# A change to a kernel

A Trainium2 kernel in Tile for eight cores. Each change is traced through the code before it is run; then its result is given, and at the end why.

## The inputs

From the reference program:

~~~python
D_MODEL = 2048
BATCH = 1
SEQ = 256
DEPTH = 2
GRID_W = 64
CTX_LEN = 256
D_MIX = D_MODEL
SGU_WIDTH = D_MIX // 2
SGU_GROUPS = 8
SGU_GROUP_DIM = SGU_WIDTH // SGU_GROUPS
CHUNK = 128
ATTN_WIDTH = D_MIX - SGU_WIDTH
HEAD_DIM = 128
N_Q_HEADS = ATTN_WIDTH // HEAD_DIM
N_KV_HEADS = 2
KV_WIDTH = N_KV_HEADS * HEAD_DIM
Q_BLOCK = 128
ROPE_THETA = 10000.0
EPS = 1e-6
SPLIT_POINTS = (
    SGU_WIDTH,
    2 * SGU_WIDTH,
    3 * SGU_WIDTH,
    3 * SGU_WIDTH + ATTN_WIDTH,
    3 * SGU_WIDTH + ATTN_WIDTH + KV_WIDTH,
    3 * SGU_WIDTH + ATTN_WIDTH + 2 * KV_WIDTH,
)
KV_START = SPLIT_POINTS[3]
KV_END = SPLIT_POINTS[5]
D_IN = SPLIT_POINTS[5] + ATTN_WIDTH
kernel_name = "hybrid_sgu_gqa_prefix_dit_block"
_drawn_inputs = setup_float32
def setup_float32(seed: int = 0) -> dict:
    key = jax.random.key(0)
    ks = jax.random.split(key, 16)
    f32 = jnp.float32
    nrm = lambda k, shape: jax.random.normal(k, shape, f32)
    return {
        "x": nrm(ks[0], (BATCH, SEQ, D_MODEL)),
        "c": nrm(ks[1], (BATCH, D_MODEL)),
        "ctx": nrm(ks[2], (BATCH, CTX_LEN, D_MODEL)),
        "c_ctx": nrm(ks[3], (D_MODEL,)),
        "norm_w": 1.0 + 0.02 * nrm(ks[4], (DEPTH, D_MODEL)),
        "w_mod": 0.5 * D_MODEL ** -0.5 * nrm(ks[5], (DEPTH, D_MODEL, 3 * D_MODEL)),
        "b_mod": 0.01 * nrm(ks[6], (DEPTH, 3 * D_MODEL)),
        "w_in": D_MODEL ** -0.5 * nrm(ks[7], (DEPTH, D_MODEL, D_IN)),
        "w_sgu": CHUNK ** -0.5 * nrm(ks[8], (DEPTH, SGU_GROUPS, CHUNK, CHUNK)),
        "b_sgu": 1.0 + 0.02 * nrm(ks[9], (DEPTH, SGU_GROUPS, CHUNK)),
        "v_norm_w": 1.0 + 0.02 * nrm(ks[10], (DEPTH, SGU_GROUPS, SGU_GROUP_DIM)),
        "q_norm_w": 1.0 + 0.02 * nrm(ks[11], (DEPTH, HEAD_DIM)),
        "k_norm_w": 1.0 + 0.02 * nrm(ks[12], (DEPTH, HEAD_DIM)),
        "w_out": D_MIX ** -0.5 * nrm(ks[13], (DEPTH, D_MIX, D_MODEL)),
    }
def setup_float32(seed=0):
    import zlib
    import numpy as np
    out = dict(_drawn_inputs(seed))
    spreads = {}
    factors = {'ctx': 5.516,
     'norm_w': 8.0,
     'b_mod': 6.729,
     'b_sgu': 8.0,
     'v_norm_w': 8.0,
     'q_norm_w': 8.0,
     'k_norm_w': 8.0}
    for name, (base, spread) in spreads.items():
        noise = np.random.default_rng([zlib.crc32(name.encode()), seed]).standard_normal(out[name].shape)
        drawn = base * np.exp(spread * noise) if base else spread * noise
        out[name] = __import__('jax').numpy.asarray(drawn.astype(out[name].dtype))
    for name, factor in factors.items():
        out[name] = (out[name] * factor).astype(out[name].dtype)
    return out
def setup_inputs():
    return {k: jnp.asarray(v).astype(jnp.bfloat16) for k, v in setup_float32(0).items()}
~~~

## The kernel

This version passes the check below.

~~~python
import numpy as np
from concourse import mybir
import concourse.bass as bass
from concourse.masks import make_identity
BF = mybir.dt.bfloat16
F32 = mybir.dt.float32
ACT = mybir.ActivationFunctionType
ALU = mybir.AluOpType
GROUPS = [list(range(8))]
D = 2048
KT = 16
EPS = 1e-6
X, C = 0, 1
KC = 516
def input_shard_spec():
    return {}
def _rope_consts():
    rows = 256 // 64
    row_id = np.repeat(np.arange(rows), 64)
    col_id = np.tile(np.arange(64), rows)
    inv = 10000.0 ** (-np.arange(0, 64, 2, dtype=np.float32) / 64)
    ar = row_id.astype(np.float32)[:, None] * inv[None]
    ac = col_id.astype(np.float32)[:, None] * inv[None]
    ang = np.concatenate([ar, ar, ac, ac], axis=-1).astype(np.float32)
    cos, sin = np.cos(ang).astype(np.float32), np.sin(ang).astype(np.float32)
    d = np.arange(128)
    first = (d % 64) < 32
    sign = np.where(first, -1.0, 1.0).astype(np.float32)
    swap = np.where(first, d + 32, d - 32)
    rot = np.zeros((128, 128), np.float32)
    rot[swap, d] = sign
    q = np.concatenate([cos.T, sin.T, rot], axis=1).astype(np.float32)
    tc_ = cos.reshape(2, 128, 128).transpose(1, 0, 2).reshape(128, 256)
    ts_ = (sin * sign[None]).reshape(2, 128, 128).transpose(1, 0, 2).reshape(128, 256)
    kt = np.zeros((8, 128, KC), np.float32)
    for r in range(8):
        isk = (r % 4) < 2
        rope = isk and r < 4
        kt[r, :, 0:256] = tc_ if rope else 1.0
        kt[r, :, 256:512] = ts_ if rope else 0.0
        kt[r, :, 512:514] = -0.5 if isk else 0.0
        kt[r, :, 514] = 128.0 ** 0.5 if isk else 0.0
        kt[r, :, 515] = 0.0 if isk else 1.0
    return q, kt.reshape(1024, KC)
def kernel(tc, ins, outs):
    nc = tc.nc
    out = outs[0]
    x_d, ctx_d = ins["x"][0], ins["ctx"][0]
    w_in, w_out, w_mod = ins["w_in"], ins["w_out"], ins["w_mod"]
    sp = nc.sync.partition_id()
    def reg(e, hi, eng=None):
        return (eng or nc.sync).snap(e).with_bounds(min_val=0, max_val=hi)
    off_f = reg(sp * 256, 1792)
    rr = reg(sp, 7)
    off_r = reg(sp * 128, 896)
    off = dict(u=off_r, v=off_r + 1024, za=off_r + 2048, q=off_r + 3072, zb=off_r + 4608,
               kv=reg(4096 + 128 * (sp % 4), 4480))
    pe_off = reg((nc.tensor.partition_id() // 4) * 4096, 4096, nc.tensor)
    dve_g = reg(nc.vector.partition_id() // 4, 1, nc.vector)
    qc_np, kc_np = _rope_consts()
    qc_d = nc.inline_tensor(qc_np)
    kc_d = nc.inline_tensor(kc_np)
    pools = []
    def pool_of(fn, **kw):
        p = fn(**kw)
        pools.append(p)
        return p.__enter__()
    sb = pool_of(tc.sbuf_pool, name="sb", bufs=1)
    ps = pool_of(tc.psum_pool, name="ps", bufs=1)
    def big(name, shape=(128, 256)):
        return ps.tile(list(shape), F32, name=name, tag="big", bufs=3)
    def aux(name, shape, dt=F32, tag="aux", bufs=2):
        return ps.tile(shape, dt, name=name, tag=tag, bufs=bufs)
    def tmp(name, shape, dt=F32, bufs=2, tag=None):
        return sb.tile(shape, dt, name=name, tag=tag or name, bufs=bufs)
    def rsqrt(dst, src, n):
        w = src.shape[-1]
        e = tmp("eps", [128, 4], bufs=4)
        nc.vector.tensor_scalar(e[:, 0:w], src, n * EPS, None, ALU.add)
        nc.gpsimd.tensor_tensor(dst, e[:, 0:w], mhalf[:, 0:w], op=ALU.pow)
    flow, gates = [], []
    def load(dst, src, window=3):
        ins_ = nc.sync.dma_start(out=dst, in_=src)
        for g in gates + flow[-window:][:1] * (len(flow) >= window):
            tc.add_manual_dep(ins_.ins, g.ins.name,
                              mybir.DependencyInfo(mybir.DependencyClass.Sync, mybir.DependencyReason.DATA),
                              reason="load order")
        gates.clear()
        flow.append(ins_)
    ident = sb.tile([128, 128], BF, name="ident")
    make_identity(nc, ident[:])
    mhalf = sb.tile([128, 8], F32, name="mhalf")
    nc.vector.memset(mhalf[:], -0.5)
    junk = sb.tile([128, 1], F32, name="junk")
    rows = sb.tile([32, 128], BF, name="rows")
    rows2 = sb.tile([20, 128], BF, name="rows2")
    ones = sb.tile([128, 8], BF, name="ones")
    nc.vector.memset(ones[:], 1.0)
    identf = sb.tile([128, 128], F32, name="identf")
    nc.gpsimd.tensor_copy(identf[:], ident[:])
    identD = sb.tile([128, 128], F32, name="identD")
    nc.vector.tensor_scalar(identD[:], ident[:], float(D) ** 0.5, None, ALU.mult)
    def wmod_load(l, part, tag, bufs):
        wv = w_mod[l].rearrange("(k p) c -> p k c", p=128)
        t = sb.tile([128, KT, 256], BF, name=f"wm{l}_{part}", tag=tag, bufs=bufs)
        for k0 in (0, 8):
            load(t[:, k0:k0 + 8, :], wv[:, k0:k0 + 8, bass.ds(off_f + part * D, 256)])
        return t
    def win_load(l, which):
        wv = w_in[l].rearrange("(k p) c -> p k c", p=128)
        w = sb.tile([128, KT, 128], BF, name=f"w{which}{l}", tag="w" + {"u1": "u0", "q1": "q0", "kv1": "kv0", "v1": "v0"}.get(f"{which}{l}", f"{which}{l}"))
        for k0 in (0, 8):
            load(w[:, k0:k0 + 8, :], wv[:, k0:k0 + 8, bass.ds(off[which], 128)])
        return w
    def wout_load(l):
        wo = sb.tile([128, KT, 256], BF, name=f"wo{l}", tag=("wo", "wm")[l], bufs=(1, 3)[l])
        wv = w_out[l].rearrange("(k p) c -> p k c", p=128)
        for k0 in (0, 8):
            load(wo[:, k0:k0 + 8, :], wv[:, k0:k0 + 8, bass.ds(off_f, 256)])
        return wo
    bm = ins["b_mod"].rearrange("l (a f) -> (l a) f", a=3)
    nc.scalar.dma_start(out=rows[0:16, :], in_=ins["c"][0].rearrange("(k p) -> k p", p=128))
    nc.scalar.dma_start(out=rows[16:32, :], in_=ins["c_ctx"].rearrange("(k p) -> k p", p=128))
    wm0 = [sb.tile([128, KT, 256], BF, name=f"wm0_{part}", tag="wm", bufs=3) for part in range(2)]
    def wmod_half(l, part, t, k0):
        wv = w_mod[l].rearrange("(k p) c -> p k c", p=128)
        load(t[:, k0:k0 + 8, :], wv[:, k0:k0 + 8, bass.ds(off_f + part * D, 256)])
    xloc = sb.tile([128, 4, 256], BF, name="xloc")
    for part, src in ((X, x_d), (C, ctx_d)):
        nc.sync.dma_start(out=xloc[:, 2 * part:2 * part + 2, :],
                          in_=src.rearrange("(i p) c -> p i c", p=128)[:, :, bass.ds(off_f, 256)])
    wmod_half(0, 0, wm0[0], 0)
    wmod_half(0, 0, wm0[0], 8)
    wmod_half(0, 1, wm0[1], 0)
    nc.scalar.dma_start(out=rows2[18:20, :], in_=ins["q_norm_w"][:, :])
    nc.sync.dma_start(out=rows2[0:12, :], in_=bm[:, bass.ds(off_f, 256)].rearrange("a (t p) -> a t p", p=128))
    nc.sync.dma_start(out=rows2[12:16, :], in_=ins["norm_w"][:, bass.ds(off_f, 256)].rearrange("a (t p) -> a t p", p=128))
    nc.sync.dma_start(out=rows2[16:18, :], in_=ins["v_norm_w"][:, bass.ds(rr, 1), :])
    W = [{}, {}]
    kc = sb.tile([128, KC], F32, name="kc")
    nc.sync.dma_start(out=kc[:], in_=kc_d[bass.ds(off_r, 128), :])
    wkb = sb.tile([128, 2, 128], BF, name="wkb")
    qc = sb.tile([128, 640], F32, name="qc")
    wsg = sb.tile([128, 2, 128], BF, name="wsg")
    bsg = sb.tile([128, 2, 128], BF, name="bsg")
    cosT, sinT, rotM = qc[:, 0:256], qc[:, 256:512], qc[:, 512:640]
    cosK, sinK = kc[:, 0:256], kc[:, 256:512]
    def rbuf(name, shape, dt=BF):
        return sb.tile(shape, dt, name=name)
    ssA0 = rbuf("ssA0", [128, 8, 4], F32)
    ssA1 = [rbuf(f"ssA1{p}", [128, 8, 2], F32) for p in range(2)]
    hA = [rbuf(f"hA{l}", [128, 2 - l, 8, 512]) for l in range(2)]
    kvR = rbuf("kvR", [128, 8, 256])
    kvA = [rbuf(f"kvA{l}", [128, 8, 256]) for l in range(2)]
    mixA = [rbuf(f"mixA{p}", [128, 2, 8, 256]) for p in range(2)]
    mixB = rbuf("mixB", [128, 2, 8, 256])
    oA = [rbuf(f"oA{tt}", [128, 8, 256]) for tt in range(2)]
    shared = ([ssA0[:], ssA1[0][:], ssA1[1][:]] + [hA[0][:, 0], hA[0][:, 1], hA[1][:, 0], kvR[:]] +
              [kvA[0][:], kvA[1][:]] + [m[:, t] for m in (*mixA, mixB) for t in range(2)] + [oA[0][:], oA[1][:]])
    with tc.collective(replica_groups=GROUPS, shared_outs=shared, sems=len(shared)) as cc:
        nsem = [0]
        def bcast(dst, src, **kw):
            s = cc.sems[nsem[0]]
            nsem[0] += 1
            cc.remote_dma_broadcast_einops(dst, src, remote_sem=s, **(kw or dict(repeat="R p f -> S p R f")))
            cc.wait_inc(s, 16, acquire=[dst])
        ET = mybir.EngineType
        region = tc.manual_schedule(engines={ET.PE, ET.DVE, ET.Activation, ET.Pool})
        region.__enter__()
        ssl = sb.tile([128, 4], F32, name="ssl0")
        for tt in range(4):
            sq = tmp("sqx", [128, 256], BF)
            if tt % 2:
                nc.scalar.activation(sq[:], xloc[:, tt, :], ACT.Square, accum_out=ssl[:, tt:tt + 1])
            else:
                nc.vector.scalar_tensor_tensor(sq[:], xloc[:, tt, :], 1.0, xloc[:, tt, :], ALU.mult, ALU.mult,
                                               accum_out=ssl[:, tt:tt + 1])
        bcast(ssA0[:], ssl[:])
        gates.append(cc.last_trigger)
        wmod_half(0, 1, wm0[1], 8)
        W[0]["u"] = win_load(0, "u")
        wkv0 = sb.tile([128, KT, 128], BF, name="wkv0", tag="wkv0")
        wv_ = w_in[0].rearrange("(k p) c -> p k c", p=128)
        load(wkv0[:, 0:8, :], wv_[:, 0:8, bass.ds(off["kv"], 128)])
        svec = sb.tile([128, 64], F32, name="svec")
        rT = aux("rT", [128, 32], BF)
        nc.tensor.transpose(rT[:], rows[:], ident[0:32, 0:32])
        nc.vector.tensor_copy(svec[:, 0:32], rT[:])
        th_c = sb.tile([128, 32], F32, name="th_c")
        nc.scalar.activation(th_c[:], svec[:, 0:32], ACT.Tanh, scale=0.5)
        scf = sb.tile([128, 32], F32, name="scf")
        nc.vector.tensor_scalar(th_c[:], th_c[:], 1.0, 0.5, ALU.add, ALU.mult)
        nc.vector.tensor_tensor(scf[:], th_c[:], svec[:, 0:32], op=ALU.mult)
        sc = sb.tile([128, 2, 2, KT], BF, name="sc")
        nc.vector.tensor_copy(sc[:, 0].rearrange("p a b -> p (a b)"), scf[:])
        nc.vector.tensor_tensor(sc[:, 1].rearrange("p a b -> p (a b)"), scf[:],
                                sc[:, 0].rearrange("p a b -> p (a b)"), op=ALU.subtract)
        mod = [sb.tile([128, 6, 2], F32, name=f"mod{l}") for l in range(2)]
        def mod_mm(l, part, wm):
            pm = aux(f"pm{l}_{part}", [128, 2, 2, 2])
            for t in range(2):
                for k in range(KT):
                    nc.tensor.matmul(pm[:, t], lhsT=wm[:, k, t * 128:(t + 1) * 128],
                                     rhs=sc[:, :, :, k], start=(k == 0), stop=(k == KT - 1))
            return pm
        def mod_sum(pm):
            m = tmp("msum", [128, 2, 2])
            nc.vector.tensor_reduce(out=m[:], in_=pm[:].rearrange("p t s c -> p t c s"), axis=mybir.AxisListType.X,
                                    op=ALU.add)
            return m
        def mod_fin(l, part, pm):
            m, s = mod_sum(pm), 2 * part
            nc.vector.tensor_tensor(mod[l][:, s:s + 2, :], m[:],
                                    svec[:, 32 + 6 * l + s:32 + 6 * l + s + 2].unsqueeze(2).to_broadcast([128, 2, 2]),
                                    op=ALU.add)
        def a_fin(l, pm):
            m = mod_sum(pm)
            for t in range(2):
                nc.vector.tensor_scalar(a_loc[l][:, t, :], m[:, t, :], svec[:, 44 + 2 * l + t:45 + 2 * l + t],
                                        b1[:, 2 * l + t:2 * l + t + 1], ALU.mult, ALU.add)
        def mod_calc(l, part, wm):
            mod_fin(l, part, mod_mm(l, part, wm))
        a_loc = [sb.tile([128, 2, 2], F32, name=f"a_loc{l}") for l in range(2)]
        def gate_bc(l, part):
            g = sb.tile([128, 256], F32, name=f"g_bc{l}{part}", tag=f"g_bc{part}")
            pg = aux(f"pg{l}{part}", [128, 256])
            for t in range(2):
                nc.tensor.matmul(pg[:, t * 128:t * 128 + 128],
                                 lhsT=mod[l][:, 4 + t, part:part + 1].to_broadcast([128, 128]),
                                 rhs=identf[:], start=True, stop=True)
            nc.scalar.activation(g[:], pg[:], ACT.Copy)
            return g
        def local_h(l, part, pts):
            hl = sb.tile([128, 2, 256], BF, name=f"hl{l}{part}", tag=f"hl{part}")
            for t in range(2):
                a_s, sh_s = a_loc[l][:, t, part:part + 1], mod[l][:, t, part:part + 1]
                if t == 0:
                    nc.vector.tensor_scalar(hl[:, t, :], pts[t], a_s, sh_s, ALU.mult, ALU.add)
                else:
                    last[0] = nc.scalar.activation(hl[:, t, :], pts[t], ACT.Identity, bias=sh_s, scale=a_s)
            return hl
        def send_h(l, part, pts):
            hl = local_h(l, part, pts)
            bcast(hA[l][:, part], hl[:].rearrange("p t f -> p (t f)"))
            return hl
        last = [None]
        def token_r(ssA, n):
            st = tmp("st", [128, 4])
            nc.vector.tensor_reduce(out=st[:, 0:n], in_=ssA[:].rearrange("p r i -> p i r"), axis=mybir.AxisListType.X,
                                    op=ALU.add)
            r = tmp("r_tok", [128, 4])
            rsqrt(r[:, 0:n], st[:, 0:n], D)
            return r
        def warm(n):
            wps = aux("wps", [128, 512], tag="S", bufs=2)
            for _ in range(n):
                nc.tensor.matmul(wps[:], lhsT=ident[:], rhs=xloc[:, 0:2, :], start=True, stop=True)
        def h0_mm(part):
            px = [big(f"px{part}")[:], aux(f"py{part}", [128, 256], tag="S", bufs=2)[:]]
            for i in range(2):
                tt = 2 * part + i
                dhi = tmp("dhi", [128, 128], BF)
                dlo = tmp("dlo", [128, 128], BF)
                nc.vector.tensor_scalar(dhi[:], identD[:], r0[:, tt:tt + 1], None, ALU.mult)
                nc.vector.scalar_tensor_tensor(dlo[:], identD[:], r0[:, tt:tt + 1], dhi[:], ALU.mult, ALU.subtract)
                for t in range(2):
                    for s, dd in enumerate((dhi, dlo)):
                        nc.tensor.matmul(px[t][:, i * 128:i * 128 + 128], lhsT=xloc[:, tt, t * 128:t * 128 + 128],
                                         rhs=dd[:], start=(s == 0), stop=(s == 1))
            return px
        pm0 = mod_mm(0, 0, wm0[0])
        r0 = token_r(ssA0, 4)
        px = h0_mm(C)
        rT2 = aux("rT2", [128, 20], BF)
        nc.tensor.transpose(rT2[:], rows2[:], ident[0:20, 0:20])
        nc.vector.tensor_copy(svec[:, 32:52], rT2[:])
        b1 = sb.tile([128, 4], F32, name="b1")
        for l in range(2):
            nc.vector.scalar_tensor_tensor(b1[:, 2 * l:2 * l + 2], svec[:, 34 + 6 * l:36 + 6 * l], 1.0,
                                           svec[:, 44 + 2 * l:46 + 2 * l], ALU.add, ALU.mult)
        mod_fin(0, 0, pm0)
        a_fin(0, mod_mm(0, 1, wm0[1]))
        send_h(0, C, px)
        gates.append(cc.last_trigger)
        send_h(0, X, h0_mm(X))
        W[0]["kv"] = wkv0
        load(wkv0[:, 8:16, :], wv_[:, 8:16, bass.ds(off["kv"], 128)])
        for l in range(2):
            nc.sync.dma_start(out=wkb[:, l, :], in_=ins["k_norm_w"][l].partition_broadcast(128))
        W[0]["q"] = win_load(0, "q")
        load(qc[:], qc_d[:, :])
        W[0]["v"] = win_load(0, "v")
        for l in range(2):
            nc.sync.dma_start(out=bsg[:, l, :],
                              in_=ins["b_sgu"][l, bass.ds(rr, 1), :].rearrange("g p -> (g p)").partition_broadcast(128))
            nc.sync.dma_start(out=wsg[:, l, :],
                              in_=ins["w_sgu"][l, bass.ds(rr, 1)].rearrange("g p q -> (g p) q"))
        W[0]["za"] = win_load(0, "za")
        W[0]["zb"] = win_load(0, "zb")
        wouts = [wout_load(0)]
        wm0g = wmod_load(0, 2, "wm", 3)
        cosW = sb.tile([128, 2, 2, 128], F32, name="cosW")
        sinW = sb.tile([128, 2, 2, 128], F32, name="sinW")
        wsgT = sb.tile([128, 2, 128], BF, name="wsgT")
        rotW = sb.tile([128, 2, 128], BF, name="rotW")
        def prep_k(l):
            wk = tmp("wkE", [128, 128], bufs=1)
            nc.gpsimd.tensor_scalar(wk[:], wkb[:, l, :], kc[:, 514:515], kc[:, 515:516], ALU.mult, ALU.add)
            w4 = wk[:].rearrange("p (a h d) -> p a h d", a=2, h=2)
            for i in range(2):
                nc.gpsimd.tensor_tensor(cosW[:, l, i, :], cosK[:, i * 128:i * 128 + 128], wk[:], op=ALU.mult)
                s4 = sinK[:, i * 128:i * 128 + 128].rearrange("p (a h d) -> p a h d", a=2, h=2)
                o4 = sinW[:, l, i, :].rearrange("p (a h d) -> p a h d", a=2, h=2)
                for h in range(2):
                    nc.gpsimd.tensor_tensor(o4[:, :, h, :], s4[:, :, h, :], w4[:, :, 1 - h, :], op=ALU.mult)
        def prep_q():
            for l in range(2):
                nc.gpsimd.tensor_scalar(rotW[:, l, :], rotM, svec[:, 50 + l:51 + l], None, ALU.mult)
        def prep_s():
            pw = aux("pw", [128, 2, 128], BF)
            for i in range(2):
                nc.tensor.transpose(pw[:, i, :], wsg[:, i, :], ident[:])
            nc.vector.tensor_copy(wsgT[:], pw[:])
        def feat(l, which, part, mid=None):
            p = big(f"p{which}")
            for k in range(KT):
                if mid and k == 8:
                    mid()
                nc.tensor.matmul(p[:], lhsT=W[l][which][:, k, :],
                                 rhs=hA[l][:, part, k // 2, (k % 2) * 256:(k % 2) * 256 + 256],
                                 start=(k == 0), stop=(k == KT - 1))
            return p
        def u_part(l, part):
            p = feat(l, "u", part)
            gu = tmp("gu", [128, 256])
            nc.scalar.activation(gu[:], p[:], ACT.Gelu_apprx_tanh)
            return gu
        def v_part(l, part, gu, mid=None):
            p = big("pv")
            for i in range(2):
                if mid and i:
                    mid()
                for k in range(KT):
                    nc.tensor.matmul(p[:, i * 128:i * 128 + 128],
                                     lhsT=hA[l][:, part, k // 2, (k % 2) * 256 + i * 128:(k % 2) * 256 + i * 128 + 128],
                                     rhs=W[l]["v"][:, k, :], start=(k == 0), stop=(k == KT - 1))
            gv = tmp("gv", [128, 256])
            nc.scalar.activation(gv[:], p[:], ACT.Gelu_apprx_tanh)
            yield
            ssv = tmp("ssv", [128, 2])
            sqv = tmp("sqv", [128, 128])
            for i in range(2):
                nc.vector.scalar_tensor_tensor(sqv[:], gv[:, i * 128:i * 128 + 128], 1.0, gv[:, i * 128:i * 128 + 128],
                                               ALU.mult, ALU.mult, accum_out=ssv[:, i:i + 1])
            rv = tmp("rv", [128, 2])
            rsqrt(rv[:], ssv[:], 128)
            yield
            vn = tmp("vn", [128, 256], BF)
            for i in range(2):
                nc.vector.tensor_scalar(vn[:, i * 128:i * 128 + 128], gv[:, i * 128:i * 128 + 128],
                                        rv[:, i:i + 1], 128.0 ** 0.5, ALU.mult, ALU.mult)
            yield
            spt = aux("spt", [128, 256])
            for i in range(2):
                nc.tensor.matmul(spt[:, i * 128:i * 128 + 128], lhsT=vn[:, i * 128:i * 128 + 128],
                                 rhs=wsgT[:, l, :], start=True, stop=True)
            s = tmp("s", [128, 256])
            nc.vector.scalar_tensor_tensor(s[:].rearrange("p (c q) -> p c q", c=2),
                                           spt[:].rearrange("p (c q) -> p c q", c=2), svec[:, 48 + l:49 + l],
                                           bsg[:, l, :].unsqueeze(1).to_broadcast([128, 2, 128]), ALU.mult, ALU.add)
            us = tmp("us", [128, 256])
            nc.gpsimd.tensor_tensor(us[:], (gu[0] if isinstance(gu, list) else gu)[:], s[:], op=ALU.mult)
            yield us
        def kv_partial(part, hl):
            for i in range(2):
                pp = big("pkp", (128, 512))
                for t in range(2):
                    nc.tensor.matmul(pp[:], lhsT=hl[:, t, i * 128:i * 128 + 128], rhs=wkvr[:, t, :],
                                     start=(t == 0), stop=(t == 1))
                o = kvp[:, 4 * part:4 * part + 4, i * 128:i * 128 + 128]
                src = pp[:].rearrange("p (q c) -> p q c", q=4)
                if i == 0 or part == X:
                    nc.scalar.activation(o, src, ACT.Copy)
                else:
                    last[0] = nc.vector.tensor_copy(o, src)
        def kv_sum():
            p = big("pk1")
            for s in range(8):
                nc.tensor.matmul(p[:], lhsT=ident[:], rhs=kvR[:, s, :], start=(s == 0), stop=(s == 7))
            return p
        def kv_part(l):
            p = big("pk")
            hf = hA[l][:].rearrange("p a r f -> p (a r f)")
            for i in range(2):
                for k in range(KT):
                    nc.tensor.matmul(p[:, i * 128:i * 128 + 128],
                                     lhsT=hf[:, bass.ds(pe_off + (k * 256 + i * 128), 128)],
                                     rhs=W[l]["kv"][:, k, :], start=(k == 0), stop=(k == KT - 1))
            return p
        def kv_fin(l, p):
            ssk = tmp("ssk", [128, 2])
            sqk = tmp("sqk", [128, 128])
            for i in range(2):
                nc.scalar.activation(sqk[:], p[:, i * 128:i * 128 + 128], ACT.Square, accum_out=ssk[:, i:i + 1])
            rk = tmp("rk", [128, 2])
            msk = tmp("msk", [128, 2])
            nc.vector.tensor_scalar(msk[:], ssk[:], 128 * EPS, None, ALU.add)
            nc.gpsimd.tensor_tensor(rk[:], msk[:], kc[:, 512:514], op=ALU.pow)
            k1 = tmp("k1", [128, 256], tag="e1")
            k2 = tmp("k2", [128, 256], tag="e2")
            a4 = k2[:].rearrange("p (a h d) -> p a h d", a=4, h=2)
            b4 = p[:].rearrange("p (a h d) -> p a h d", a=4, h=2)
            s4 = sinW[:, l].rearrange("p i d -> p (i d)").rearrange("p (a h d) -> p a h d", a=4, h=2)
            for h in range(2):
                nc.vector.tensor_tensor(a4[:, :, h, :], b4[:, :, 1 - h, :], s4[:, :, h, :], op=ALU.mult)
            nc.vector.tensor_tensor(k1[:], p[:], cosW[:, l].rearrange("p i d -> p (i d)"), op=ALU.mult)
            nc.vector.tensor_tensor(k1[:], k1[:], k2[:], op=ALU.add)
            kvl = tmp("kvl", [128, 256], BF)
            for i in range(2):
                last[0] = nc.vector.tensor_scalar(kvl[:, i * 128:i * 128 + 128], k1[:, i * 128:i * 128 + 128],
                                                  rk[:, i:i + 1], None, ALU.mult)
            bcast(kvA[l][:], kvl[:])
        def kv_recv(l):
            kvs = sb.tile([128, 2, 2, 256], BF, name=f"kvs{l}", tag="kvs")
            nc.vector.tensor_copy(kvs[:].rearrange("p a b f -> p (a b) f").unsqueeze(2),
                                  kvA[l][:].rearrange("p (a g) f -> p a g f", g=2)[:, :, bass.ds(dve_g, 1), :])
            yield
            pk = aux("pkT", [128, 512], BF)
            for part in range(2):
                for i in range(2):
                    o = part * 256 + i * 128
                    nc.tensor.transpose(pk[:, o:o + 128], kvs[:, part, 0, i * 128:i * 128 + 128], ident[:])
            kT = sb.tile([128, 512], BF, name=f"kT{l}", tag="kT")
            nc.vector.tensor_copy(kT[:], pk[:])
            yield kT, kvs
        def q_part(l, part):
            v = feat(l, "q", part)
            sq = tmp("sqq", [128, 256], BF)
            nc.scalar.activation(sq[:], v[:], ACT.Square)
            qb = tmp("qb", [128, 256], BF)
            if part == X:
                nc.scalar.activation(qb[:], v[:], ACT.Copy)
            yield
            pq = aux("pq", [128, 2])
            for i in range(2):
                nc.tensor.matmul(pq[:, i:i + 1], lhsT=sq[:, i * 128:i * 128 + 128], rhs=ones[:, 0:1],
                                 start=True, stop=True)
            rq = tmp("rq", [128, 2])
            rsqrt(rq[:], pq[:], 128)
            qT = tmp("qT", [128, 256], BF)
            wq = svec[:, 50 + l:51 + l]
            if part == X:
                pr = aux("pr", [128, 256])
                nc.tensor.matmul(pr[:], lhsT=rotW[:, l, :], rhs=qb[:], start=True, stop=True)
                q1 = tmp("q1", [128, 256], tag="e1")
                nc.vector.scalar_tensor_tensor(q1[:], v[:], wq, cosT, ALU.mult, ALU.mult)
                q2 = tmp("q2", [128, 256], tag="e2")
                nc.vector.tensor_tensor(q2[:], pr[:], sinT, op=ALU.mult)
                nc.vector.tensor_tensor(qT[:], q1[:], q2[:], op=ALU.add)
            else:
                nc.vector.tensor_scalar(qT[:], v[:], wq, None, ALU.mult)
            yield qT, rq
        def att(l, part, q, kv):
            qT, rq = q
            kT, kvs = kv
            k0 = 256 if part == C else 0
            nk = 512 - k0
            nkt = nk // 128
            PT = tmp("PT", [128, 4, 256], BF)
            Ss, nms, Ps, ses, dgs = [], [], [], [], []
            for qi in range(2):
                S = aux("S", [128, 512], tag="S", bufs=2)[:, 0:nk]
                nc.tensor.matmul(S, lhsT=qT[:, qi * 128:qi * 128 + 128], rhs=kT[:, k0:512],
                                 start=True, stop=True)
                mx = tmp("mx", [128, 1], bufs=4)
                nc.vector.reduce_max(out=mx[:], in_=S, axis=mybir.AxisListType.X)
                nm = tmp("nm", [128, 1], bufs=4)
                nc.vector.tensor_scalar(nm[:], mx[:], rq[:, qi:qi + 1], -1.0, ALU.mult, ALU.mult)
                Ss.append(S)
                nms.append(nm)
            yield
            for qi in range(2):
                P = tmp("P", [128, 512], BF, bufs=4)
                se = tmp("se", [128, 1], bufs=4)
                nc.scalar.activation(P[:, 0:nk], Ss[qi], ACT.Exp, bias=nms[qi][:], scale=rq[:, qi:qi + 1],
                                     accum_out=se[:])
                Ps.append(P)
                ses.append(se)
            yield
            for qi in range(2):
                rs = tmp("rs", [128, 1], bufs=4)
                nc.vector.reciprocal(rs[:], ses[qi][:])
                dg = tmp("dg", [128, 128], BF, bufs=4)
                nc.vector.tensor_scalar(dg[:], ident[:], rs[:], None, ALU.mult)
                dgs.append(dg)
            yield
            if part == C:
                pp = aux("pp", [128, 2, 2, 128], tag="pp", bufs=1)
                for qi in range(2):
                    for kt in range(2):
                        nc.tensor.matmul(pp[:, kt, qi, :], lhsT=Ps[qi][:, kt * 128:kt * 128 + 128], rhs=dgs[qi][:],
                                         start=True, stop=True)
                nc.scalar.activation(PT[:, 0:2, :], pp[:].rearrange("p k q t -> p k (q t)"), ACT.Copy)
                yield
            else:
                for qi in range(2):
                    pp = aux("pp", [128, 4, 128], **(dict(tag="big", bufs=3) if l and qi else dict(tag="pp", bufs=1)))
                    for kt in range(nkt):
                        nc.tensor.matmul(pp[:, kt, :], lhsT=Ps[qi][:, kt * 128:kt * 128 + 128], rhs=dgs[qi][:],
                                         start=True, stop=True)
                    nc.scalar.activation(PT[:, 0:nkt, qi * 128:qi * 128 + 128], pp[:, 0:nkt, :], ACT.Copy)
                    yield
            po = aux("po", [128, 256])
            for kt in range(nkt):
                g = k0 // 128 + kt
                nc.tensor.matmul(po[:], lhsT=kvs[:, g // 2, 1, (g % 2) * 128:(g % 2) * 128 + 128], rhs=PT[:, kt, :],
                                 start=(kt == 0), stop=(kt == nkt - 1))
            yield po
        def z_part(l, which, part, mid=None):
            p = feat(l, which, part, mid)
            th = tmp("th", [128, 256], BF)
            nc.scalar.activation(th[:], p[:], ACT.Tanh, scale=0.5)
            yield
            z = tmp(which, [128, 256])
            nc.vector.scalar_tensor_tensor(z[:], th[:], 1.0, p[:], ALU.add, ALU.mult)
            yield z
        def new_mix(l, part):
            return sb.tile([128, 2, 256], BF, name=f"mix{l}{part}", tag=f"mix{part}")
        def mix_send(mix, dst, t, o, z):
            w = nc.vector.scalar_tensor_tensor(mix[:, t, :], o[:], 0.5, z[:], ALU.mult, ALU.mult)
            bcast(dst[:, t], mix[:, t, :])
            return w
        warm(7)
        u0 = {C: u_part(0, C)}
        u0[X] = u_part(0, X)
        prep_k(0)
        warm(3)
        kv_fin(0, kv_part(0))
        prep_q()
        qg = {p: q_part(0, p) for p in (X, C)}
        vg = {p: v_part(0, p, u0[p]) for p in (X, C)}
        kg = kv_recv(0)
        q0, us0 = {}, {}
        next(qg[C])
        next(qg[X])
        q0[C] = next(qg[C])
        next(vg[C])
        q0[X] = next(qg[X])
        next(vg[C])
        next(vg[X])
        next(kg)
        prep_s()
        next(vg[X])
        zg = {"zaC": z_part(0, "za", C), "zaX": z_part(0, "za", X)}
        next(zg["zaX"])
        kv0 = next(kg)
        ag = {p: att(0, p, q0[p], kv0) for p in (X, C)}
        mix0 = [new_mix(0, p) for p in range(2)]
        pos = {}
        next(vg[X])
        next(vg[C])
        next(zg["zaC"])
        us0[X] = next(vg[X])
        next(ag[X])
        next(ag[X])
        us0[C] = next(vg[C])
        zg["zbX"] = z_part(0, "zb", X)
        next(zg["zbX"])
        zaX = next(zg["zaX"])
        next(ag[X])
        next(ag[C])
        next(ag[X])
        next(ag[C])
        next(ag[X])
        mix_send(mix0[X], mixA[X], 0, us0[X], zaX)
        zbX = next(zg["zbX"])
        next(ag[C])
        def mid():
            pos["X"] = next(ag[X])
            mix_send(mix0[X], mixA[X], 1, pos["X"], zbX)
            next(ag[C])
        zg["zbC"] = z_part(0, "zb", C, mid=mid)
        next(zg["zbC"])
        wm1 = [wmod_load(1, 0, "wm", 3)]
        gates.append(cc.last_trigger)
        wm1.append(wmod_load(1, 1, "wm", 3))
        zaC = next(zg["zaC"])
        mix_send(mix0[C], mixA[C], 0, us0[C], zaC)
        pm0g = mod_mm(0, 2, wm0g)
        zbC = next(zg["zbC"])
        mix_send(mix0[C], mixA[C], 1, next(ag[C]), zbC)
        prep_k(1)
        xn = [sb.tile([128, 256], F32, name=f"xn{tt}") for tt in range(4)]
        ssl1 = [sb.tile([128, 2], F32, name=f"ssl1{part}") for part in range(2)]
        def out_mm(p, i, mixR, wo, ts):
            for t in ts:
                for r in range(8):
                    nc.tensor.matmul(p[:], lhsT=mixR[:, t, r, i * 128:i * 128 + 128], rhs=wo[:, 8 * t + r, :],
                                     start=(t == 0 and r == 0), stop=(t == 1 and r == 7))
        def out0_fin(part, i, p):
            x_ = xn[2 * part + i]
            yg = tmp("yg", [128, 256])
            nc.vector.tensor_tensor(yg[:], p[:], g0[part][:], op=ALU.mult)
            nc.vector.tensor_tensor(x_[:], yg[:], xloc[:, 2 * part + i, :], op=ALU.add)
            sq = tmp("sqx", [128, 256], BF)
            last[0] = nc.scalar.activation(sq[:], x_[:], ACT.Square, accum_out=ssl1[part][:, i:i + 1])
            if i == 1:
                bcast(ssA1[part][:], ssl1[part][:])
        def out0(part, i):
            p = big("pout")
            out_mm(p, i, mixA[part], wouts[0], (0, 1))
            out0_fin(part, i, p)
        def h1_dg(r):
            dgs = []
            for i in range(2):
                dg = tmp("dgf", [128, 128])
                nc.vector.tensor_scalar(dg[:], identD[:], r[:, i:i + 1], None, ALU.mult)
                dgs.append(dg)
            return dgs
        def h1(part, dgs):
            pts = [big(f"ph{part}")[:], aux(f"pi{part}", [128, 256], tag="S", bufs=2)[:]]
            for i in range(2):
                for t in range(2):
                    nc.tensor.matmul(pts[t][:, i * 128:i * 128 + 128], lhsT=xn[2 * part + i][:, t * 128:t * 128 + 128],
                                     rhs=dgs[i][:], start=True, stop=True)
            return pts
        def win_half(t, which, k0):
            wv = w_in[1].rearrange("(k p) c -> p k c", p=128)
            load(t[:, k0:k0 + 8, :], wv[:, k0:k0 + 8, bass.ds(off[which], 128)])
        mod_fin(0, 2, pm0g)
        g0 = {}
        pX = [big(f"poutX{i}") for i in range(2)]
        for i in range(2):
            out_mm(pX[i], i, mixA[X], wouts[0], (0,))
        g0[X] = gate_bc(0, X)
        for i in range(2):
            out_mm(pX[i], i, mixA[X], wouts[0], (1,))
            out0_fin(X, i, pX[i])
        gates.append(last[0])
        wkvr = sb.tile([128, 2, 512], BF, name="wkvr", tag="wkvr")
        load(wkvr[:], w_in[1][bass.ds(off_f, 256), 4096:4608].rearrange("(t p) c -> p t c", p=128))
        W[1]["q"] = win_load(1, "q")
        W[1]["v"] = sb.tile([128, KT, 128], BF, name="wv1", tag="wv0")
        win_half(W[1]["v"], "v", 0)
        kvp = sb.tile([128, 8, 256], BF, name="kvp")
        g0[C] = gate_bc(0, C)
        out0(C, 0)
        mod_calc(1, 0, wm1[0])
        dX = h1_dg(token_r(ssA1[X], 2))
        out0(C, 1)
        a_fin(1, mod_mm(1, 1, wm1[1]))
        hlX = send_h(1, X, h1(X, dX))
        gates.append(last[0])
        win_half(W[1]["v"], "v", 8)
        W[1]["u"] = sb.tile([128, KT, 128], BF, name="wu1", tag="wu0")
        win_half(W[1]["u"], "u", 0)
        warm(3)
        kv_partial(X, hlX)
        warm(5)
        dC = h1_dg(token_r(ssA1[C], 2))
        kv_partial(C, local_h(1, C, h1(C, dC)))
        bcast(kvR[:], kvp[:], rearrange="R P S F -> S P R F")
        gates.append(last[0])
        win_half(W[1]["u"], "u", 8)
        W[1]["za"] = win_load(1, "za")
        W[1]["zb"] = sb.tile([128, KT, 128], BF, name="wzb1", tag="wzb1")
        win_half(W[1]["zb"], "zb", 0)
        qg1 = q_part(1, X)
        next(qg1)
        nc.scalar.activation(junk[:], mhalf[:, 0:1], ACT.Gelu_apprx_tanh)
        q1_ = next(qg1)
        u1 = [None]
        kg = kv_recv(1)
        vg1 = v_part(1, X, u1, mid=lambda: kv_fin(1, kv_sum()))
        next(vg1)
        gates.append(last[0])
        win_half(W[1]["zb"], "zb", 8)
        wm1g = sb.tile([128, KT, 256], BF, name="wm1_2", tag="wm", bufs=3)
        wouts.append(wout_load(1))
        next(vg1)
        u1[0] = u_part(1, X)
        next(vg1)
        zg1 = z_part(1, "za", X)
        next(zg1)
        next(kg)
        us1 = next(vg1)
        warm(3)
        mix1 = new_mix(1, X)
        kv1 = next(kg)
        warm(2)
        za1 = next(zg1)
        last[0] = mix_send(mix1, mixB, 0, us1, za1)
        gates.append(last[0])
        wmod_half(1, 2, wm1g, 0)
        wmod_half(1, 2, wm1g, 8)
        ag1 = att(1, X, q1_, kv1)
        next(ag1)
        next(ag1)
        zg1 = z_part(1, "zb", X)
        next(zg1)
        next(ag1)
        next(ag1)
        next(ag1)
        zb = next(zg1)
        po = next(ag1)
        mix_send(mix1, mixB, 1, po, zb)
        pf = [big(f"pf{i}") for i in range(2)]
        for i in range(2):
            out_mm(pf[i], i, mixB, wouts[1], (0,))
        mod_calc(1, 2, wm1g)
        g1 = gate_bc(1, X)
        warm(2)
        def fin(i, yg, xr):
            o_l = tmp("o_l", [128, 256], BF)
            nc.vector.tensor_tensor(o_l[:], yg[:], xr, op=ALU.add)
            bcast(oA[i][:], o_l[:])
            nc.sync.dma_start(out=out[0, i * 128:i * 128 + 128, :], in_=oA[i][:].rearrange("p r f -> p (r f)"))
        for i in range(2):
            out_mm(pf[i], i, mixB, wouts[1], (1,))
        for i in range(2):
            yg = tmp("yg", [128, 256])
            nc.vector.tensor_tensor(yg[:], pf[i][:], g1[:], op=ALU.mult)
            fin(i, yg, xn[i][:])
        region.__exit__(None, None, None)
    for p in reversed(pools):
        p.__exit__(None, None, None)
~~~

## The check

Each version is built for the chip and then run in the instruction-level simulator with its race detector on. The run must end, and the outputs must be finite and agree with the reference within bounds. A version can fail by a data race, a semaphore race, a deadlock, NaN or inf, wrong values, a read of memory that it has not written, or a refusal by the build. The simulator fills memory that was never written with NaN and refuses most reads of bytes that still belong to an earlier tile. Tile gives a tile its slot at its first write; tiles of one tag take their slots in the order in which the code first writes them, while other ready work may be reordered; a deadlock over slots is found when the kernel is built.

## Change 1, to the kernel above

~~~diff
--- before.py
+++ after.py
@@ -29,7 +29,11 @@
     swap = np.where(first, d + 32, d - 32)
     rot = np.zeros((128, 128), np.float32)
     rot[swap, d] = sign
-    q = np.concatenate([cos.T, sin.T, rot], axis=1).astype(np.float32)
+    tq = np.zeros((128, 2, 64), np.float32)
+    for j, f in enumerate((cos, sin)):
+        tq[0:64, j, 0:4] = f.T[0:64, 0:256:64]
+        tq[64:128, j, :] = f.T[64:128, 0:64]
+    q = np.concatenate([tq.reshape(128, 128), rot], axis=1).astype(np.float32)
     tc_ = cos.reshape(2, 128, 128).transpose(1, 0, 2).reshape(128, 256)
     ts_ = (sin * sign[None]).reshape(2, 128, 128).transpose(1, 0, 2).reshape(128, 256)
     kt = np.zeros((8, 128, KC), np.float32)
@@ -55,7 +59,6 @@
     off_r = reg(sp * 128, 896)
     off = dict(u=off_r, v=off_r + 1024, za=off_r + 2048, q=off_r + 3072, zb=off_r + 4608,
                kv=reg(4096 + 128 * (sp % 4), 4480))
-    pe_off = reg((nc.tensor.partition_id() // 4) * 4096, 4096, nc.tensor)
     dve_g = reg(nc.vector.partition_id() // 4, 1, nc.vector)
     qc_np, kc_np = _rope_consts()
     qc_d = nc.inline_tensor(qc_np)
@@ -131,31 +134,30 @@
                           in_=src.rearrange("(i p) c -> p i c", p=128)[:, :, bass.ds(off_f, 256)])
     wmod_half(0, 0, wm0[0], 0)
     wmod_half(0, 0, wm0[0], 8)
-    wmod_half(0, 1, wm0[1], 0)
     nc.scalar.dma_start(out=rows2[18:20, :], in_=ins["q_norm_w"][:, :])
     nc.sync.dma_start(out=rows2[0:12, :], in_=bm[:, bass.ds(off_f, 256)].rearrange("a (t p) -> a t p", p=128))
     nc.sync.dma_start(out=rows2[12:16, :], in_=ins["norm_w"][:, bass.ds(off_f, 256)].rearrange("a (t p) -> a t p", p=128))
     nc.sync.dma_start(out=rows2[16:18, :], in_=ins["v_norm_w"][:, bass.ds(rr, 1), :])
     W = [{}, {}]
     kc = sb.tile([128, KC], F32, name="kc")
-    nc.sync.dma_start(out=kc[:], in_=kc_d[bass.ds(off_r, 128), :])
     wkb = sb.tile([128, 2, 128], BF, name="wkb")
-    qc = sb.tile([128, 640], F32, name="qc")
+    qc = sb.tile([128, 256], F32, name="qc")
+    qt = sb.tile([128, 2, 256], F32, name="qt")
     wsg = sb.tile([128, 2, 128], BF, name="wsg")
     bsg = sb.tile([128, 2, 128], BF, name="bsg")
-    cosT, sinT, rotM = qc[:, 0:256], qc[:, 256:512], qc[:, 512:640]
+    cosT, sinT, rotM = qt[:, 0, :], qt[:, 1, :], qc[:, 128:256]
     cosK, sinK = kc[:, 0:256], kc[:, 256:512]
     def rbuf(name, shape, dt=BF):
         return sb.tile(shape, dt, name=name)
     ssA0 = rbuf("ssA0", [128, 8, 4], F32)
     ssA1 = [rbuf(f"ssA1{p}", [128, 8, 2], F32) for p in range(2)]
     hA = [rbuf(f"hA{l}", [128, 2 - l, 8, 512]) for l in range(2)]
-    kvR = rbuf("kvR", [128, 8, 256])
+    kvR = [rbuf(f"kvR{l}", [128, 8, 256]) for l in range(2)]
     kvA = [rbuf(f"kvA{l}", [128, 8, 256]) for l in range(2)]
     mixA = [rbuf(f"mixA{p}", [128, 2, 8, 256]) for p in range(2)]
     mixB = rbuf("mixB", [128, 2, 8, 256])
     oA = [rbuf(f"oA{tt}", [128, 8, 256]) for tt in range(2)]
-    shared = ([ssA0[:], ssA1[0][:], ssA1[1][:]] + [hA[0][:, 0], hA[0][:, 1], hA[1][:, 0], kvR[:]] +
+    shared = ([ssA0[:], ssA1[0][:], ssA1[1][:]] + [hA[0][:, 0], hA[0][:, 1], hA[1][:, 0], kvR[0][:], kvR[1][:]] +
               [kvA[0][:], kvA[1][:]] + [m[:, t] for m in (*mixA, mixB) for t in range(2)] + [oA[0][:], oA[1][:]])
     with tc.collective(replica_groups=GROUPS, shared_outs=shared, sems=len(shared)) as cc:
         nsem = [0]
@@ -169,19 +171,23 @@
         region.__enter__()
         ssl = sb.tile([128, 4], F32, name="ssl0")
         for tt in range(4):
-            sq = tmp("sqx", [128, 256], BF)
+            sq = tmp("sqx", [128, 256], BF, bufs=4)
             if tt % 2:
-                nc.scalar.activation(sq[:], xloc[:, tt, :], ACT.Square, accum_out=ssl[:, tt:tt + 1])
+                sq_i = nc.scalar.activation(sq[:], xloc[:, tt, :], ACT.Square, accum_out=ssl[:, tt:tt + 1])
             else:
                 nc.vector.scalar_tensor_tensor(sq[:], xloc[:, tt, :], 1.0, xloc[:, tt, :], ALU.mult, ALU.mult,
                                                accum_out=ssl[:, tt:tt + 1])
         bcast(ssA0[:], ssl[:])
-        gates.append(cc.last_trigger)
+        gates.append(sq_i)
+        wmod_half(0, 1, wm0[1], 0)
         wmod_half(0, 1, wm0[1], 8)
+        wkvr = [None, None]
+        def wkvr_load(l):
+            wkvr[l] = sb.tile([128, 2, 512], BF, name=f"wkvr{l}")
+            load(wkvr[l][:], w_in[l][bass.ds(off_f, 256), 4096:4608].rearrange("(t p) c -> p t c", p=128))
         W[0]["u"] = win_load(0, "u")
-        wkv0 = sb.tile([128, KT, 128], BF, name="wkv0", tag="wkv0")
-        wv_ = w_in[0].rearrange("(k p) c -> p k c", p=128)
-        load(wkv0[:, 0:8, :], wv_[:, 0:8, bass.ds(off["kv"], 128)])
+        wkvr_load(0)
+        kvp = sb.tile([128, 8, 256], BF, name="kvp")
         svec = sb.tile([128, 64], F32, name="svec")
         rT = aux("rT", [128, 32], BF)
         nc.tensor.transpose(rT[:], rows[:], ident[0:32, 0:32])
@@ -259,8 +265,8 @@
             px = [big(f"px{part}")[:], aux(f"py{part}", [128, 256], tag="S", bufs=2)[:]]
             for i in range(2):
                 tt = 2 * part + i
-                dhi = tmp("dhi", [128, 128], BF)
-                dlo = tmp("dlo", [128, 128], BF)
+                dhi = tmp("dhi", [128, 128], BF, bufs=4)
+                dlo = tmp("dlo", [128, 128], BF, bufs=4)
                 nc.vector.tensor_scalar(dhi[:], identD[:], r0[:, tt:tt + 1], None, ALU.mult)
                 nc.vector.scalar_tensor_tensor(dlo[:], identD[:], r0[:, tt:tt + 1], dhi[:], ALU.mult, ALU.subtract)
                 for t in range(2):
@@ -270,7 +276,7 @@
             return px
         pm0 = mod_mm(0, 0, wm0[0])
         r0 = token_r(ssA0, 4)
-        px = h0_mm(C)
+        px = {p: h0_mm(p) for p in (C, X)}
         rT2 = aux("rT2", [128, 20], BF)
         nc.tensor.transpose(rT2[:], rows2[:], ident[0:20, 0:20])
         nc.vector.tensor_copy(svec[:, 32:52], rT2[:])
@@ -280,13 +286,12 @@
                                            svec[:, 44 + 2 * l:46 + 2 * l], ALU.add, ALU.mult)
         mod_fin(0, 0, pm0)
         a_fin(0, mod_mm(0, 1, wm0[1]))
-        send_h(0, C, px)
+        hl0 = {C: send_h(0, C, px[C])}
         gates.append(cc.last_trigger)
-        send_h(0, X, h0_mm(X))
-        W[0]["kv"] = wkv0
-        load(wkv0[:, 8:16, :], wv_[:, 8:16, bass.ds(off["kv"], 128)])
+        load(kc[:], kc_d[bass.ds(off_r, 128), :])
+        hl0[X] = send_h(0, X, px[X])
         for l in range(2):
-            nc.sync.dma_start(out=wkb[:, l, :], in_=ins["k_norm_w"][l].partition_broadcast(128))
+            load(wkb[:, l, :], ins["k_norm_w"][l].partition_broadcast(128))
         W[0]["q"] = win_load(0, "q")
         load(qc[:], qc_d[:, :])
         W[0]["v"] = win_load(0, "v")
@@ -314,6 +319,11 @@
                 for h in range(2):
                     nc.gpsimd.tensor_tensor(o4[:, :, h, :], s4[:, :, h, :], w4[:, :, 1 - h, :], op=ALU.mult)
         def prep_q():
+            for j in range(2):
+                nc.gpsimd.tensor_copy(qt[0:64, j, :].rearrange("p (r c) -> p r c", r=4),
+                                      qc[0:64, 64 * j:64 * j + 4].unsqueeze(2).to_broadcast([64, 4, 64]))
+                nc.gpsimd.tensor_copy(qt[64:128, j, :].rearrange("p (r c) -> p r c", r=4),
+                                      qc[64:128, 64 * j:64 * j + 64].unsqueeze(1).to_broadcast([64, 4, 64]))
             for l in range(2):
                 nc.gpsimd.tensor_scalar(rotW[:, l, :], rotM, svec[:, 50 + l:51 + l], None, ALU.mult)
         def prep_s():
@@ -371,31 +381,22 @@
             us = tmp("us", [128, 256])
             nc.gpsimd.tensor_tensor(us[:], (gu[0] if isinstance(gu, list) else gu)[:], s[:], op=ALU.mult)
             yield us
-        def kv_partial(part, hl):
+        def kv_partial(l, part, hl):
             for i in range(2):
                 pp = big("pkp", (128, 512))
                 for t in range(2):
-                    nc.tensor.matmul(pp[:], lhsT=hl[:, t, i * 128:i * 128 + 128], rhs=wkvr[:, t, :],
+                    nc.tensor.matmul(pp[:], lhsT=hl[:, t, i * 128:i * 128 + 128], rhs=wkvr[l][:, t, :],
                                      start=(t == 0), stop=(t == 1))
                 o = kvp[:, 4 * part:4 * part + 4, i * 128:i * 128 + 128]
                 src = pp[:].rearrange("p (q c) -> p q c", q=4)
-                if i == 0 or part == X:
+                if i == 0 or (l and part == X):
                     nc.scalar.activation(o, src, ACT.Copy)
                 else:
                     last[0] = nc.vector.tensor_copy(o, src)
-        def kv_sum():
+        def kv_sum(l):
             p = big("pk1")
             for s in range(8):
-                nc.tensor.matmul(p[:], lhsT=ident[:], rhs=kvR[:, s, :], start=(s == 0), stop=(s == 7))
-            return p
-        def kv_part(l):
-            p = big("pk")
-            hf = hA[l][:].rearrange("p a r f -> p (a r f)")
-            for i in range(2):
-                for k in range(KT):
-                    nc.tensor.matmul(p[:, i * 128:i * 128 + 128],
-                                     lhsT=hf[:, bass.ds(pe_off + (k * 256 + i * 128), 128)],
-                                     rhs=W[l]["kv"][:, k, :], start=(k == 0), stop=(k == KT - 1))
+                nc.tensor.matmul(p[:], lhsT=ident[:], rhs=kvR[l][:, s, :], start=(s == 0), stop=(s == 7))
             return p
         def kv_fin(l, p):
             ssk = tmp("ssk", [128, 2])
@@ -530,12 +531,14 @@
             w = nc.vector.scalar_tensor_tensor(mix[:, t, :], o[:], 0.5, z[:], ALU.mult, ALU.mult)
             bcast(dst[:, t], mix[:, t, :])
             return w
+        for p in (C, X):
+            kv_partial(0, p, hl0[p])
+        bcast(kvR[0][:], kvp[:], rearrange="R P S F -> S P R F")
         warm(7)
         u0 = {C: u_part(0, C)}
         u0[X] = u_part(0, X)
         prep_k(0)
-        warm(3)
-        kv_fin(0, kv_part(0))
+        kv_fin(0, kv_sum(0))
         prep_q()
         qg = {p: q_part(0, p) for p in (X, C)}
         vg = {p: v_part(0, p, u0[p]) for p in (X, C)}
@@ -579,10 +582,10 @@
             pos["X"] = next(ag[X])
             mix_send(mix0[X], mixA[X], 1, pos["X"], zbX)
             next(ag[C])
+        gates.append(cc.last_trigger)
+        wm1 = [wmod_load(1, 0, "wm", 3)]
         zg["zbC"] = z_part(0, "zb", C, mid=mid)
         next(zg["zbC"])
-        wm1 = [wmod_load(1, 0, "wm", 3)]
-        gates.append(cc.last_trigger)
         wm1.append(wmod_load(1, 1, "wm", 3))
         zaC = next(zg["zaC"])
         mix_send(mix0[C], mixA[C], 0, us0[C], zaC)
@@ -602,7 +605,7 @@
             yg = tmp("yg", [128, 256])
             nc.vector.tensor_tensor(yg[:], p[:], g0[part][:], op=ALU.mult)
             nc.vector.tensor_tensor(x_[:], yg[:], xloc[:, 2 * part + i, :], op=ALU.add)
-            sq = tmp("sqx", [128, 256], BF)
+            sq = tmp("sqx", [128, 256], BF, bufs=4)
             last[0] = nc.scalar.activation(sq[:], x_[:], ACT.Square, accum_out=ssl1[part][:, i:i + 1])
             if i == 1:
                 bcast(ssA1[part][:], ssl1[part][:])
@@ -637,12 +640,10 @@
             out_mm(pX[i], i, mixA[X], wouts[0], (1,))
             out0_fin(X, i, pX[i])
         gates.append(last[0])
-        wkvr = sb.tile([128, 2, 512], BF, name="wkvr", tag="wkvr")
-        load(wkvr[:], w_in[1][bass.ds(off_f, 256), 4096:4608].rearrange("(t p) c -> p t c", p=128))
+        wkvr_load(1)
         W[1]["q"] = win_load(1, "q")
         W[1]["v"] = sb.tile([128, KT, 128], BF, name="wv1", tag="wv0")
         win_half(W[1]["v"], "v", 0)
-        kvp = sb.tile([128, 8, 256], BF, name="kvp")
         g0[C] = gate_bc(0, C)
         out0(C, 0)
         mod_calc(1, 0, wm1[0])
@@ -655,11 +656,10 @@
         W[1]["u"] = sb.tile([128, KT, 128], BF, name="wu1", tag="wu0")
         win_half(W[1]["u"], "u", 0)
         warm(3)
-        kv_partial(X, hlX)
-        warm(5)
+        kv_partial(1, X, hlX)
         dC = h1_dg(token_r(ssA1[C], 2))
-        kv_partial(C, local_h(1, C, h1(C, dC)))
-        bcast(kvR[:], kvp[:], rearrange="R P S F -> S P R F")
+        kv_partial(1, C, local_h(1, C, h1(C, dC)))
+        bcast(kvR[1][:], kvp[:], rearrange="R P S F -> S P R F")
         gates.append(last[0])
         win_half(W[1]["u"], "u", 8)
         W[1]["za"] = win_load(1, "za")
@@ -668,11 +668,15 @@
         qg1 = q_part(1, X)
         next(qg1)
         nc.scalar.activation(junk[:], mhalf[:, 0:1], ACT.Gelu_apprx_tanh)
-        q1_ = next(qg1)
         u1 = [None]
         kg = kv_recv(1)
-        vg1 = v_part(1, X, u1, mid=lambda: kv_fin(1, kv_sum()))
+        q1l = []
+        def midv():
+            q1l.append(next(qg1))
+            kv_fin(1, kv_sum(1))
+        vg1 = v_part(1, X, u1, mid=midv)
         next(vg1)
+        q1_ = q1l[0]
         gates.append(last[0])
         win_half(W[1]["zb"], "zb", 8)
         wm1g = sb.tile([128, KT, 256], BF, name="wm1_2", tag="wm", bufs=3)
~~~

### Trace

1. Hunks in order.
 - `_rope_consts`: the q table shrinks to 128 table columns plus `rot`, and `qc` goes from 640 to 256 columns.
 - `pe_off` is removed.
 - The first half-load of `wm0[1]` moves into the region, and the direct `kc` load is removed.
 - New tile `qt` [128,2,256] F32, and `kvR` becomes two tiles, both in `shared`.
 - `sqx`, `dhi`, `dlo` go to four buffers, and a gate becomes `sq_i`.
 - `wkv0` goes, `wkvr0`/`wkvr1` arrive, and `kvp` is created earlier.
 - `h0_mm` runs for C and X together; `kc` and `wkb` go through `load`.
 - `prep_q` expands `qt` on Pool.
 - `kv_partial`/`kv_sum` take `l`, `kv_part` is deleted, and layer 0 gets an exchange into `kvR[0]`.
 - The `wm1` gate and load move up; `midv` resumes `qg1` inside `v_part`.

2. Rope table. Token t is 64r+c. Dimensions 0..63 depend on r only, so `f.T[0:64, 0:256:64]` gives the four values; dimensions 64..127 depend on c, given by `f.T[64:128, 0:64]`. With j=1 the table starts at column 64, which matches `qc[..., 64 * j: ...]`. The expansion repeats each row value 64 times and the column vector four times, giving the old 256 columns. `rotM` is `qc[:, 128:256]`. Pool copies SBUF to SBUF here, and `prep_q` is traced before `q_part`, so every byte of `qt` has a writer. The values agree.

3. Does the layer-0 exchange deliver the right block? Rank s gets slot s = 4*part + quarter. Rank 0 gets X and columns 4096..4223; rank 5 gets C and columns 4224..4351. The old `kv` offset was 4096 + 128*(s%4), and the old part was s//4. These are the same blocks. `kv_sum(0)` adds eight bf16 partials by identity matmul into fp32, `start` at s=0 and `stop` at s=7. Layer 1 already has this form.

4. Is `kvp` rewritten while its first exchange reads it? Layer 1 writes the same tile, so Tile records a write after the read by the first `bcast`. `kvR[0]` and `kvR[1]` are distinct destinations. One tile joins `shared` and one `bcast` call is added, so `sems=len(shared)` still covers `nsem`.

5. PSUM. Banks are big 3, aux 2, S 2, pp 1: eight in all. `px` holds pxC and pxX in two big slots, and pyC and pyX in both S slots. No further big or S tile is written before the two `send_h` calls. Aux: rT ends, pm0_0 stays, rT2 ends at the `svec` copy, and pm0_1 takes that slot. `kv_partial(0)` needs four big tiles: C0 takes the third slot, C1 takes pxC's slot after `local_h` reads it, and so on. A [128,512] F32 tile is exactly one bank.

6. `midv`: big holds q's `v`, `pv` and then `pk1`, which is three. `next(qg1)` uses pq and pr in aux and finishes reading `v`. `q1l[0]` is filled, because `mid` runs at i=1 before the first yield. No slot cycle appears.

7. Loads. `kc` waits for the C trigger, and that trigger needs only `ssA0`, `wm0` and `rows2`. Window waits point backwards only. `wm1_0` takes the slot of wm0_0, whose last reader is `pm0`. The `wm1` gate names the already traced X send of t=0. No cycle.

8. Space. Growth in bytes per partition: qc −1536, qt +2048, wkv0 −4096, second kvR +4096, second wkvr +2048, sqx +1024, dhi +512, dlo +512. The net is +4608, so the total is needed.

9. Sum with the change, each tile padded to 32 B.
 - Constants 1888; xloc, kc (2080), wkb, qc, qt, wsg, bsg 8736.
 - Weights: wm 24576, wo 8192, seven `w` tags 28672, giving 61440.
 - Receive buffers: ss 256, hA 24576, kvR 8192, kvA 8192, mixA 16384, mixB 8192, oA 8192, giving 73984. Running total 146048.
 - ssl0, sqx 2048, wkvr 4096, kvp 4096, svec group, mod group, g_bc 2048, hl 2048, statistics: 15552.
 - dhi and dlo 2048; cosW, sinW, wsgT, rotW, wkE 5632. Running total 169280.
 - The v_part group 10368, kv group 9408, q group 3136, attention group 9728. Running total 201920.
 - th, za, zb, mix 7168; xn, ssl1, yg, dgf, o_l 8256. Total 217344.

10. The SBUF page of the Trainium skill gives 224 KiB active minus 16 KiB of descriptor scratch, about 208 KiB, or 212992 bytes. The old total is 217344 − 4608 = 212736, which fits by 256 bytes. The new total is 4352 bytes over. Do any tags share bytes? `wkvr0` and `wkvr1` have separate names and no tag, as do the two `kvR` tiles. One pool with `bufs=1` holds all of them until the end. Nothing printed lowers the total, and no printed line sets another scratch size.

11. Weighing: the exchange, the rope expansion, the slots and the load order all close. The one place left open is space: about 4.3 KiB above the usable size, met at build before anything runs. The doubt is whether the scratch reservation is really 16 KiB in this build, since no printed `dma_start` is issued from Pool. The forecast is a refusal for lack of SBUF, held with moderate confidence.

Verdict before the run: the build refuses it (chance of passing: 45 in 100).

### Result

The version was refused by the build.

~~~text
ValueError: Not enough space for pool "sb" with 212.25 kb per partition, max_allocated=0 in MemoryType.SB. There was 207.8740234375 kb per partition left
Pool allocated at kernel.py:84
~~~

## Trying a fix

Step 10 found it: pool "sb" asks for 212.25 kb, step 9's 217344 bytes, and 207.8740234375 kb, 212863 bytes, is left. The excess is 4481 bytes. Sharing a slot between `wkvr0` and `wkvr1` frees 2048, and between `wza0` and `wza1` frees 4096.

~~~diff
--- before.py
+++ after.py
@@ -112,5 +112,5 @@
     def win_load(l, which):
         wv = w_in[l].rearrange("(k p) c -> p k c", p=128)
-        w = sb.tile([128, KT, 128], BF, name=f"w{which}{l}", tag="w" + {"u1": "u0", "q1": "q0", "kv1": "kv0", "v1": "v0"}.get(f"{which}{l}", f"{which}{l}"))
+        w = sb.tile([128, KT, 128], BF, name=f"w{which}{l}", tag="w" + {"u1": "u0", "q1": "q0", "za1": "za0", "v1": "v0"}.get(f"{which}{l}", f"{which}{l}"))
         for k0 in (0, 8):
             load(w[:, k0:k0 + 8, :], wv[:, k0:k0 + 8, bass.ds(off[which], 128)])
@@ -184,5 +184,5 @@
         wkvr = [None, None]
         def wkvr_load(l):
-            wkvr[l] = sb.tile([128, 2, 512], BF, name=f"wkvr{l}")
+            wkvr[l] = sb.tile([128, 2, 512], BF, name=f"wkvr{l}", tag="wkvr")
             load(wkvr[l][:], w_in[l][bass.ds(off_f, 256), 4096:4608].rearrange("(t p) c -> p t c", p=128))
         W[0]["u"] = win_load(0, "u")
~~~

The request falls by 6144 to 211200 bytes, 1663 below the limit. Both layer-1 loads are traced after the last layer-0 matmul that reads the shared slot, so their new waits point backwards and close no cycle. The main remaining risk is a fault that the refusal hid, in the layer-0 exchange or in the `qt` expansion; none was found, so a pass is likely. Chance of passing: 84 in 100.

The patched version passed the check.

The run confirms that the fault is cured: the pool fits and no slot deadlock or race shows, though the patched version was not run on a chip. No hunk was run alone. Both layer-1 loads already follow gates placed after layer 0's reads of those slots, so no overlap is given up, nor any part of the exchange. Putting `wzb1` under the tag of layer 0's `zb` weights is another place to save 4096 bytes.

## Why change 1 failed

The pool `sb` keeps every tag's slots at once, and all tags together must fit in what is left of one partition. That a pool larger than this is refused comes from the message; the Trainium skill's SBUF page gives the size as about 208 KiB.

Before the change the pool needed 212736 bytes and fitted by 127. One `kvR` and one `wkvr` tile protected it, as did two slots each for `sqx`, `dhi` and `dlo`.

The trace in hindsight. The forecast was right. Steps 8 to 10 decided it, and step 9's total is exact.

False: step 10, "or 212992 bytes", is 212863 by the message, so "fits by 256 bytes" is 127 and "4352 bytes over" is 4481. Step 7, "needs only `ssA0`, `wm0` and `rows2`", leaves out `xloc`, which `h0_mm` reads, and `rows`, from which `sc` for `mod_mm` is made.

The message settles the open doubt over the space left, though it does not name the scratch. The patched version passed with the exchange, the rope expansion and `midv` unchanged, which bears out the forecasts of steps 2 to 6 for them; with two tags now shared, the load order closes as well.

To carry over. When a change adds or enlarges tiles, or adds `bufs`, in a pool that is nearly full, sum every tag's padded bytes times its slots and compare with the space left, allowing that the usable size may be slightly below 208 KiB.
